# A change to a kernel

A Trainium2 kernel in raw Bass. Each change is traced through the code before it is run; then its result is given, and at the end why.

## The inputs

From the reference program:

~~~python
D_MODEL = 1024
BATCH = 1
SEQ = 256
DEPTH = 2
PLE_DIM = 256
R_HEADS = 4
R_DK = 64
R_DV = 128
R_CHUNK = 128
ROPE_BASE = 10000.0
M_HEADS = 4
M_DK = 64
M_DV = 128
M_CHUNK = 64
M_CONV = 4
AB_MIX = R_HEADS * R_DV + M_HEADS * M_DV
AB_SIZES = (R_HEADS * R_DK, R_HEADS * R_DK, R_HEADS * R_DV, R_HEADS * R_DV,
            M_HEADS * M_DK, M_HEADS * M_DK, M_HEADS * M_DV, M_HEADS * M_DV,
            M_HEADS, M_HEADS)
AB_COLS = sum(AB_SIZES)
N_HEADS = 16
N_KV_GROUPS = 2
HEAD_DIM = 64
CMP_BLOCK = 32
CMP_STRIDE = 16
CMP_HIDDEN = 256
SLC_BLOCK = 64
N_SELECT = 16
WINDOW = 512
Q_BLOCK = 128
NSA_SIZES = (N_HEADS * HEAD_DIM,) + (N_KV_GROUPS * HEAD_DIM,) * 6 + (N_HEADS * 3,)
NSA_COLS = sum(NSA_SIZES)
D_FF = 2816
FFN_CONV = 3
NEG = -1e30
BIG = 1e30
EPS = 1e-6
GRID_W = 64
CTX_LEN = 256
N_EVEN = (DEPTH + 1) // 2
N_ODD = DEPTH // 2
FOURIER_GROUPS = 4
FOURIER_GROUP_DIM = 128
FOURIER_WIDTH = FOURIER_GROUPS * FOURIER_GROUP_DIM
CONV_GROUPS = 4
CONV_WIDTH = 512
def setup_inputs(seed=0):
    out = dict(first_inputs(seed))
    for name, value in second_inputs(seed + 1).items():
        if name != "x":
            out[name + "_2"] = value
    return out
def setup_inputs(seed=0):
    import zlib
    import numpy as np
    out = dict(_drawn_inputs(seed))
    spreads = {}
    factors = {'ab_conv_b': 4.736,
     'ab_ret_norm_g': 5.344,
     'ab_ig_b': 8.0,
     'ab_m_norm_g': 5.768,
     'nsa_norm_g': 7.436,
     'nsa_q_norm_g': 8.0,
     'nsa_k_norm_g': 8.0,
     'nsa_cmp_pos_k': 8.0,
     'nsa_gate_b': 6.603,
     'ffn_norm_g': 2.882,
     'ffn_conv_b': 4.158,
     'ple_norm_g': 4.304,
     'ple_gate_norm_g': 8.0,
     'ctx_2': 13.323,
     'b_mod_2': 5.339,
     'norm_mix_g_2': 7.407,
     'norm_ffn_g_2': 36.559,
     'q_norm_g_2': 64.0,
     'k_norm_g_2': 64.0,
     'sink_logit_2': 8.0,
     'b_router_g_2': 57.612,
     'b_router_e_2': 64.0,
     'nsa_cmp_pos_v': 5.985,
     'c_ctx_2': 2.701}
    for name, (base, spread) in spreads.items():
        noise = np.random.default_rng([zlib.crc32(name.encode()), seed]).standard_normal(out[name].shape)
        drawn = base * np.exp(spread * noise) if base else spread * noise
        out[name] = __import__('jax').numpy.asarray(drawn.astype(out[name].dtype))
    for name, factor in factors.items():
        out[name] = (out[name] * factor).astype(out[name].dtype)
    return out
~~~

## The kernel

This version passes the check below. Parts that the changes do not touch are left out, as marked.

~~~python
from contextlib import ExitStack
import numpy as np
import concourse.bass as bass
from concourse import mybir
F32 = mybir.dt.float32
I32 = mybir.dt.int32
U32 = mybir.dt.uint32
ALU = mybir.AluOpType
ACT = mybir.ActivationFunctionType
AXX = mybir.AxisListType.X
P = 128
D = 1024
T = 256
KC = D // P
EPS = 1e-6
# ... lines 16 to 26 left out
def constant_table():
# ... lines 28 to 34 left out
    add("ident", np.eye(P))
    add("eps", np.full((P, 1), EPS))
# ... lines 37 to 49 left out
    inv = 10000.0 ** (-np.arange(32) / 32.0)
    inv16 = 10000.0 ** (-np.arange(16) / 16.0)
    t = np.arange(T)
    ang = (t[:, None].astype(np.float32) * inv.astype(np.float32)[None, :]).astype(np.float64)
# ... lines 54 to 82 left out
    late = ("ident", "eps", "ones", "up_to", "iota", "number_in_slot", "slot_base", "token", "axcos0", "axsin0", "band0", "axcos1", "axsin1", "band1")
# ... lines 84 to 135 left out
    def step(self, instr, *keys):
        instr.then_inc(self.sem, 1)
        self.n += 1
        for k in keys:
            assert (self.name, k) not in self.table or self.table[self.name, k] == self.n, k
            self.table[self.name, k] = self.n
        return instr
    def settle(self):
        self.eng.wait_ge(self.sem, self.n)
def build_program(nc, a, out, table, PARAM_AT, stop=None):
    ctx = ExitStack()
    with ctx:
# ... lines 148 to 151 left out
        X = sb("resid", 4 * D)[:, :].rearrange("p (t d) -> p t d", t=4)
        HTF = sb("normed_t", KC * 512)[:, :]
        HT = HTF.rearrange("p (k t) -> p k t", k=KC)
# ... lines 155 to 157 left out
        Z = sb("arena", 12288)
# ... lines 159 to 163 left out
        PS = ctx.enter_context(nc.psum_tensor("psum", [P, 8, 512], F32))
        slots = [ring[:, i * 4096:(i + 1) * 4096] for i in range(RING)]
        sems = {n: sem(f"{n}_done") for n in ("pe", "act", "dve", "pool")}
# ... lines 167 to 175 left out
        ident = cst("ident")
        def upto(who, key):
            return table.get((who, key), 1)
# ... lines 179 to 307 left out
        class Tensor:
# ... lines 309 to 312 left out
            def take(self, b, who, key):
                if b in self.banks:
                    wait(self.eng, *self.banks[b])
                self.banks[b] = (who, key)
            def idle_product(self, b, n):
                if b in self.banks:
                    wait(self.eng, *self.banks[b])
                self.eng.matmul(PS[:, b, 0:n], ident, CST[:, 0:n], start=True, stop=True)
# ... lines 321 to 338 left out
        YH = HT[:, :, 256:512]
# ... lines 340 to 363 left out
        def norm_act_tile(ac, p, name, t):
            p.step(ac.activation(XS[:, t % 2, :], X[:, t, :], ACT.Square, accum_out=SM[:, 800 + t:801 + t]))
            p.settle()
            p.step(ac.activation(SM[:, 804 + t:805 + t], SM[:, 800 + t:801 + t], ACT.Sqrt, bias=cst("eps"), scale=1.0 / D), f"{name}.rs{t}")
# ... lines 368 to 375 left out
        def norm_scale(dv, p, name, t):
            dv.wait_ge(sems["act"], upto("act", f"{name}.rs{t}"))
            p.step(dv.reciprocal(SM[:, 808 + t:809 + t], SM[:, 804 + t:805 + t]))
            p.settle()
            p.step(dv.tensor_scalar(XS[:, t % 2, :], X[:, t, :], SM[:, 808 + t:809 + t], None, ALU.mult), f"{name}.xs{t}")
        def norm_dve(dv, p, name, tiles, g, shift=None, scaled=()):
# ... lines 382 to 390 left out
        def norm_columns(dv, p, name, tiles, g, shift=None):
# ... lines 392 to 413 left out
        def norm_pe(te, name, tiles):
            for t in tiles:
                te.eng.wait_ge(sems["dve"], upto("dve", f"{name}.xs{t}"))
                for hf in range(2):
                    b = norm_bank(name, t, hf)
                    te.take(b, "act" if hf and (name, t) in SHARED else "dve", f"{name}.bank{t}{hf}")
                    for j in range(4):
                        m = te.eng.transpose(PS[:, b, P * j:P * j + P], XS[:, t % 2, 4 * hf + j::8], ident)
                    te.p.step(m, f"{name}.tr{t}{hf}")
            te.norm = name
        def rows(te, name, t, bank, reader, n=512, c0=0, src=None, tag=None, last=False, kc=KC, k0=0, within=(-1, None)):
# ... lines 425 to 430 left out
            for k in range(kc):
# ... lines 432 to 435 left out
                m = te.eng.matmul(PS[:, bank, 0:n], src[:, k0 + k, P * t:P * t + P], w[:, k, :],
                                  start=(k == 0), stop=(k == kc - 1))
            te.p.step(m, f"{name}.t{t}", *([f"{name}.used"] if last else []))
        def ab_pe(te):
# ... lines 440 to 459 left out
            for t in range(2):
                pe.wait_ge(sems["dve"], upto("dve", f"ab.rot{t}"))
                te.take(t, "act", f"ab.rt{t}")
                for c in range(4):
                    m = pe.transpose(PS[:, t, P * c:P * c + P], QKR[:, t, P * c:P * c + P], ident)
# ... lines 465 to 518 left out
            def gate_columns():
                pe.wait_ge(sems["dve"], upto("dve", "ml.rows"))
                te.take(2, "dve", "ml.cols")
                for t in range(2):
                    pe.transpose(PS[:, 2, 4 * t:4 * t + 4], gates4[:, 0 + P * t:P * t + P], ident[0:4, 0:4])
                    m = pe.transpose(PS[:, 2, 8 + 4 * t:12 + 4 * t], gates4[:, 256 + P * t:256 + P * t + P], ident[0:4, 0:4])
# ... lines 525 to 545 left out
            def mixed_turn(j, t, b):
                pe.wait_ge(sems["dve"], upto("dve", f"ab.y{j}{t}"))
                te.take(b, "dve", f"ab.yt{j}{t}")
                for c in range(4):
                    m = pe.transpose(PS[:, b, P * c:P * c + P], YTOK[:, t, 512 * j + P * c:512 * j + P * c + P], ident)
                p.step(m, f"ab.ytr{j}{t}")
            def out_half(n, t, b, j, steps):
# ... lines 553 to 555 left out
                for k in range(4 * j, 4 * j + 4):
                    for step in steps.get(k, ()):
                        step()
                    m = pe.matmul(PS[:, b, :], YH[:, k, P * t:P * t + P], w[:, k, :], start=(k == 0), stop=(k == KC - 1))
# ... lines 560 to 585 left out
        def ab_act(ac, p):
# ... lines 587 to 624 left out
            for t in range(2):
                p.step(ac.activation(RTMP[:, 2 * t:2 * t + 2, :].rearrange("p a b -> p (a b)"), PS[:, 6 + t, :], ACT.Square),
                       f"ret.sq{t}")
            ac.wait_ge(sems["dve"], upto("dve", "ret.inv"))
            p.step(ac.activation(SR[:, :, 4:8], SR[:, :, 0:4], ACT.Sqrt), "ret.rs")
# ... lines 630 to 645 left out
            for t in range(2):
                p.step(ac.activation(RTMP[:, 2 * t:2 * t + 2, :].rearrange("p a b -> p (a b)"), HM[:, t, :], ACT.Square),
                       f"ml.sq{t}")
            ac.wait_ge(sems["dve"], upto("dve", "ml.inv"))
            p.step(ac.activation(SR[:, :, 4:8], SR[:, :, 0:4], ACT.Sqrt), "ml.rs")
# ... lines 651 to 658 left out
        def head_norm_sums(dv, p, tag):
            for t in range(2):
                dv.wait_ge(sems["act"], upto("act", f"{tag}.sq{t}"))
                p.step(dv.tensor_reduce(SR2[:, t, 0:4], h4(RTMP[:, 2 * t:2 * t + 2, :].rearrange("p a b -> p (a b)")), AXX, ALU.add))
            p.settle()
            p.step(dv.tensor_scalar(SR2[:, :, 4:8], SR2[:, :, 0:4], 1.0 / P, EPS, ALU.mult, ALU.add))
            p.settle()
            p.step(dv.reciprocal(SR[:, :, 0:4], SR2[:, :, 4:8]), f"{tag}.inv")
        def head_norm_apply(dv, p, tag, src, gate, dst, key):
            dv.wait_ge(sems["act"], upto("act", f"{tag}.rs"))
# ... lines 669 to 672 left out
        def ab_dve(dv, p):
# ... lines 674 to 683 left out
            def block_sums(nm, halves=(0, 1)):
# ... lines 685 to 688 left out
                if 0 in halves:
# ... lines 690 to 692 left out
                if 1 in halves:
# ... lines 694 to 801 left out
            def mixer_columns(j):
                for t in range(2):
                    dv.wait_ge(sems["pe"], upto("pe", f"ab.ytr{j}{t}"))
                    p.step(dv.tensor_tensor(YH[:, 4 * j:4 * j + 4, P * t:P * t + P], h4(PS[:, ((6, 7), (3, 4))[j][t], :]),
# ... lines 806 to 838 left out
            p.step(dv.reciprocal(den, ab))
# ... lines 840 to 859 left out
        def mod_products(dv, p, i, first, end):
            for m_, k in MOD_PAIRS[first:end]:
# ... lines 862 to 915 left out
        AC = Z[:, 6144:6144 + 1024].rearrange("p (b t) -> p b t", b=4)
# ... lines 917 to 937 left out
        def ffn_pe(te, i):
# ... lines 939 to 952 left out
            def down(d):
                te.weights(f"ffn{i}.down{d}")
                for j in (2 * d, 2 * d + 1):
                    first = j % 2 == 0
# ... lines 957 to 962 left out
                    if first:
# ... lines 964 to 970 left out
                    if first:
# ... lines 972 to 979 left out
                    product(3, (j,), (f"ffn{i}.down{d}.used",) if not first else None)
# ... lines 981 to 1013 left out
        def ffn_act(ac, p, i, after):
# ... lines 1015 to 1021 left out
            for t in range(2):
                ac.wait_ge(sems["pe"], upto("pe", f"ple{i}.e.t{t}"))
                p.settle()
                p.step(ac.activation(EJ.rearrange("p (b n) -> p b n", b=2), PS[:, 4 + 2 * t:6 + 2 * t, :], ACT.Square,
                                     accum_out=SM[:, 890 + t:891 + t]), f"ple{i}.sq{t}")
                ac.wait_ge(sems["dve"], upto("dve", f"ple{i}.inv{t}"))
                p.step(ac.activation(SM[:, 894 + t:895 + t], SM[:, 892 + t:893 + t], ACT.Sqrt), f"ple{i}.rs{t}")
# ... lines 1029 to 1045 left out
        def ffn_dve(dv, p, i):
            norm_columns(dv, p, f"n.ffn{i}", (1,), lambda t: g_ffn[i])
            for t in range(2):
                dv.wait_ge(sems["act"], upto("act", f"ple{i}.sq{t}"))
                p.step(dv.tensor_scalar(SM[:, 896 + t:897 + t], SM[:, 890 + t:891 + t], 1.0 / D, EPS, ALU.mult, ALU.add))
                p.settle()
                p.step(dv.reciprocal(SM[:, 892 + t:893 + t], SM[:, 896 + t:897 + t]), f"ple{i}.inv{t}")
                dv.wait_ge(sems["act"], upto("act", f"ple{i}.rs{t}"))
# ... lines 1054 to 1088 left out
            for c in range(FC + 1):
                if c < FC:
                    dv.wait_ge(sems["act"], upto("act", f"ffn{i}.a{c}"))
                    acc, a_ = AC[:, c % 4, :], PS[:, c % 3, 0:256]
                    p.step(dv.scalar_tensor_tensor(out=acc[:, 1:256], in0=a_[:, 0:255], scalar=f_cw[i][1][:, c:c + 1],
                                                   in1=acc[:, 1:256], op0=ALU.mult, op1=ALU.add))
                    p.settle()
                    p.step(dv.scalar_tensor_tensor(out=acc[:, 2:256], in0=a_[:, 0:254], scalar=f_cw[i][0][:, c:c + 1],
# ... lines 1097 to 1151 left out
        def emb_turn(te, i):
# ... lines 1153 to 1155 left out
            for t in range(2):
                for k in range(2):
                    m = pe.transpose(PS[:, (7, 0)[i], 256 * k + P * t:256 * k + P * t + P], ptok[:, t, P * k:P * k + P], ident)
# ... lines 1159 to 1217 left out
                    p.settle()
                    p.step(dv.tensor_tensor(X[:, t, c], X[:, t, c], SG[:, t, c], ALU.add), f"ple{i}.res{n}{t}")
                    if i == 1 and (t, n) == (0, 0):
                        norm_columns(dv, p, "n.mix0", (2, 3), lambda t: MODC[:, 0, 1, 1, :], lambda t: MODC[:, 0, 1, 0, :])
                if i == 1:
                    dv.wait_ge(sems["pe"], upto("pe", f"n.mix0.tr{t + 2}1"))
                norm_scale(dv, p, PLE_NEXT[i], t)
        NQ = Z[:, 0:2048].rearrange("p (t n) -> p t n", t=2)
        NQT = Z[:, 2048:4096].rearrange("p (c t) -> p c t", c=8)
        NK = Z[:, 4096:5120].rearrange("p (t a g u e) -> p t a g u e", t=2, a=2, g=2, u=2)
        NB = [Z[:, o:o + 1024].rearrange("p (u n) -> p u n", u=2) for o in (0, 1024, 4096)]
# ... lines 1229 to 1234 stand in the diff
        HPART = Z[:, 8704:9216].rearrange("p (v n) -> p v n", v=2)
        HIDT = Z[:, 9216:9336].rearrange("p (v c n) -> p v c n", v=2, c=2)
        KCN = Z[0:30, 9336:9464]
        KCT = SM[:, 256:316].rearrange("p (g u n) -> p g u n", g=2, u=2)
        VC = Z[0:NC_CMP, 12102:12230].rearrange("p (g e) -> p g e", g=2)
        VB = Z[0:120, 9558:10582].rearrange("p (g h e) -> p g h e", g=2, h=8)
        SC = Z[:, 10582:11062].rearrange("p (t h n) -> p t h n", t=2, h=16)
        PCT = Z[0:120, 11062:11574].rearrange("p (t g q) -> p t g q", t=2, g=2)
        GTS = Z[:, 11574:11670].rearrange("p (t n) -> p t n", t=2)
        NMX = Z[:, 11670:11734]
        NSUM = Z[:, 11734:11798]
        NGS = Z[:, 11798:11862]
        NST = Z[:, 11862:12102]
# ... lines 1248 to 1259 left out
        def nsa_pe(te):
# ... lines 1261 to 1306 left out
                te.take(5, "dve", "nsa.vc")
                for g in range(2):
                    for c in range(2):
                        m = pe.matmul(PS[0:15, 5, 64 * g:64 * g + 64], HIDT[:, 1, c, 15 * g:15 * g + 15], w2[:, 1, c, :],
                                      start=(c == 0), stop=(c == 1))
                p.step(m, "nsa.cmpv", "nsa.c.used")
            def query_turn(n, t):
                b = 2 * t + n
                pe.wait_ge(sems["dve"], upto("dve", f"nsa.qn{n}{t}"))
                te.take(b, "dve", f"nsa.qt{n}{t}")
                for c in range(4):
                    m = pe.transpose(PS[:, b, P * c:P * c + P], NQ[:, t, 512 * n + P * c:512 * n + P * c + P], ident)
# ... lines 1319 to 1327 stand in the diff
                te.take(t, "dve", f"nsa.sc{t}")
                for c in range(8):
                    m = pe.matmul(PS[:, t, 30 * c:30 * c + 30], NQT[:, c, P * t:P * t + P], KCT[:, c // 4].rearrange("p u n -> p (u n)"),
                                  start=True, stop=True)
                p.step(m, f"nsa.cs{t}")
            def weights_turn(t):
                pe.wait_ge(sems["dve"], upto("dve", f"nsa.cp{t}"))
                te.take(2 + t, "dve", f"nsa.pct{t}")
                for g in range(2):
                    m = pe.transpose(PS[0:120, 2 + t, P * g:P * g + P], SC[:, t, 8 * g:8 * g + 8, :].rearrange("p h n -> p (h n)"), ident)
                p.step(m, f"nsa.pctr{t}")
            te.weights("nsa.q0")
# ... lines 1340 to 1366 left out
            p.step(pe.transpose(PS[:, 6, 0:30], KCN, ident[0:30, 0:30]), "nsa.kctr")
# ... lines 1368 to 1380 left out
                block_scores(1)
            rows(te, "nsa.s", 1, 5, ("dve", "nsa.kn1"), last=True, within=(4, second_scores))
            weights_turn(0)
            weights_turn(1)
            for t in range(2):
                if t == 0:
                    pe.wait_ge(sems["dve"], upto("dve", "nsa.vb"))
                pe.wait_ge(sems["dve"], upto("dve", f"nsa.pct{t}"))
                for g in range(2):
                    bank = (6, 2)[t] + g
                    te.take(bank, ("dve", "act")[t], f"nsa.oc{t}{g}")
                    for c in range(4):
# ... lines 1393 to 1400 stand in the diff
                if w < n:
                    t, c = HEADS2[w]
                    L = P * (t + 1)
                    if (t, c) == (1, 0):
                        pe.wait_ge(sems["dve"], upto("dve", "nsa.kt1"))
                    for u in range(2):
                        o, b = 64 * u, 2 * (w % 2) + u
                        te.take(b, "dve", f"nsa.m{w}{u}")
                        p.step(pe.matmul(PS[:, b, 0:2 * L].rearrange("p (a l) -> p a l", a=2), NQT[o:o + 64, c, P * t:P * t + P],
# ... lines 1410 to 1420 stand in the diff
                            m = pe.transpose(PS[:, 4 + u, P * j:P * j + P], NB[v % 3][:, u, P * j:P * j + P], ident)
                        p.step(m, f"nsa.ptr{v}{u}")
                if w >= 2:
                    v = w - 2
                    t, c = HEADS2[v]
                    gi = v // 4
                    if v % 4 == 3:
                        pe.wait_ge(sems["dve"], upto("dve", f"nsa.gs{gi}"))
                        for a_ in range(2):
                            b = 2 * ((w + 1) % 2) + a_
                            te.take(b, "act", f"nsa.bc{gi}{a_}")
                            for j in range(4):
                                for u in range(2):
                                    q = 16 * gi + 8 * a_ + 2 * j + u
                                    m = pe.matmul(PS[64 * u:64 * u + 64, b, P * j:P * j + P], NGS[:, q:q + 1].to_broadcast([P, 64]), ident,
                                                  start=True, stop=True)
                            p.step(m, f"nsa.bcp{gi}{a_}")
                    for u in range(2):
                        wait(pe, ("dve", "act")[u], f"nsa.pt{v}{u}")
                    for a_ in range(2):
                        if v % 4 == 0:
                            te.take(6 + a_, "dve", f"nsa.acc{gi}")
                        for j in range(t + 1):
                            for u in range(2):
                                o = P * ((t + 1) * a_ + j)
                                m = pe.matmul(PS[64 * u:64 * u + 64, 6 + a_, P * (c % 4):P * (c % 4) + P], NV[:, j, a_, c // 4, :],
                                              NPT[v % 2][:, u, o:o + P], start=(j == 0), stop=(j == t))
                    p.step(m, f"nsa.pv{v}")
            for t in range(2):
                pe.wait_ge(sems["dve"], upto("dve", f"nsa.y{2 * t + 1}"))
                for n in range(2):
                    rows(te, f"nsa.out{n}", t, 4 + 2 * t + n, ("dve", f"nsa.res{n}{t}"), src=YH, last=t == 1,
                         within={(1, 0): (0, lambda: emb_turn(te, 1)), (1, 1): (0, lambda: norm_pe(te, "n.ffn1", (0,)))}.get((t, n), (-1, None)))
        def nsa_act(ac, p, after):
            def squares(src, key, cols=512, rows_=P):
                p.settle()
                p.step(ac.activation(NSQ[0:rows_, 0, 0:cols], src[0:rows_, 0:cols], ACT.Square), key + ".sq")
            def root(key, o, n, rows_=P):
                ac.wait_ge(sems["dve"], upto("dve", key + ".inv"))
                p.step(ac.activation(NST[0:rows_, o:o + n], NST[0:rows_, o:o + n], ACT.Sqrt), key + ".rs")
            def queries(n, t):
# ... lines 1462 to 1465 left out
                squares(QSUM(n, t) if n or t else PS[:, 0, :], f"nsa.q{n}{t}")
                root(f"nsa.q{n}{t}", 16 * (2 * n + t), 8)
# ... lines 1468 to 1474 left out
                ac.wait_ge(sems["pe"], upto("pe", f"nsa.hidden{v}"))
                p.step(ac.activation(HPART[:, v, :], PS[:, 5 - v, 0:256], ACT.Copy), f"nsa.part{v}")
            ac.wait_ge(sems["pe"], upto("pe", "nsa.hsum"))
            p.step(ac.activation(HIDT.rearrange("p v c n -> p (v c n)"), PS[:, 7, 0:120], ACT.Gelu_apprx_tanh), "nsa.hidt")
            ac.wait_ge(sems["pe"], upto("pe", "nsa.cmpk"))
            squares(PS[:, 6, :], "nsa.kc", 64, 30)
            root("nsa.kc", 96, 1, 30)
            queries(1, 1)
            queries(0, 1)
            ac.wait_ge(sems["pe"], upto("pe", "nsa.s.t0"))
            squares(PS[:, 4, :], "nsa.k0")
# ... lines 1486 to 1498 stand in the diff
                    if w < n:
                        L = P * (HEADS2[w][0] + 1)
                        ac.wait_ge(sems["dve"], upto("dve", f"nsa.m{w}{u}"))
                        for a_ in range(2):
                            o, q = L * a_, 16 * (w // 4) + 8 * a_ + 2 * (w % 4) + u
                            p.step(ac.activation(NB[w % 3][:, u, o:o + L], NB[w % 3][:, u, o:o + L], ACT.Exp, bias=NMX[:, q:q + 1],
                                                 scale=-1.0, accum_out=NSUM[:, q:q + 1]), *([f"nsa.e{w}{u}"] if a_ else []))
                    v = w - 1
                    if u == 0 and 0 <= v < n:
                        L = P * (HEADS2[v][0] + 1)
                        ac.wait_ge(sems["pe"], upto("pe", f"nsa.ptr{v}1"))
# ... lines 1510 to 1512 left out
                if w >= 2 and (w - 2) % 4 == 3:
# ... lines 1514 to 1516 left out
                    for a_ in range(2):
                        ac.wait_ge(sems["pe"], upto("pe", f"nsa.bcp{gi}{a_}"))
                        p.step(ac.activation(NBC[:, a_, :], PS[:, 2 * ((w + 1) % 2) + a_, :], ACT.Copy), f"nsa.bc{gi}{a_}")
        def nsa_dve(dv, p):
# ... lines 1521 to 1525 left out
            def mean(key, src, ng, o, rows_=P):
                dv.wait_ge(sems["act"], upto("act", key + ".sq"))
                s = NST[0:rows_, o:o + ng]
                p.step(dv.tensor_reduce(s, src.rearrange("p (h e) -> p h e", h=ng), AXX, ALU.add))
                p.settle()
                p.step(dv.tensor_scalar(s, s, 1.0 / 64, EPS, ALU.mult, ALU.add))
                p.settle()
                p.step(dv.reciprocal(s, s), key + ".inv")
                return s
            def scale_query(n, t, s):
                dv.wait_ge(sems["act"], upto("act", f"nsa.q{n}{t}.rs"))
                p.step(dv.tensor_tensor(NQ[:, t, 512 * n:512 * n + 512].rearrange("p (h e) -> p h e", h=8),
                                        (QSUM(n, t) if n or t else PS[:, 0, :]).rearrange("p (h e) -> p h e", h=8),
                                        s.unsqueeze(2).to_broadcast([P, 8, 64]), ALU.mult), f"nsa.qn{n}{t}")
            def query_copy(n, t):
                dv.wait_ge(sems["pe"], upto("pe", f"nsa.qtr{n}{t}"))
# ... lines 1542 to 1548 stand in the diff
                    for u in range(2):
# ... lines 1550 to 1560 stand in the diff
                for g in range(2):
                    src = PS[64 * g:64 * g + 64, 6 + v, 0:T].rearrange("p (n b s) -> p n b s", b=8, s=2)
                    for s_ in range(2):
                        r = slice(64 * s_, 64 * s_ + 64)
# ... lines 1565 to 1574 stand in the diff
                p.step(dv.tensor_tensor(dst, part, PS[:, QBANK[which], :], ALU.add), key)
            def query_norm(n, t):
                scale_query(n, t, mean(f"nsa.q{n}{t}", NSQ[:, 0, :], 8, 16 * (2 * n + t)))
            p.settle()
            p.step(dv.tensor_tensor(QS[1], QA[1, 0], QA[1, 1], ALU.add))
            p.step(dv.tensor_tensor(QS[3], QA[0, 0], QA[1, 0], ALU.subtract))
            p.settle()
            p.step(dv.tensor_tensor(QS[2], QS[1], QA[0, 0], ALU.subtract))
            p.settle()
            p.step(dv.tensor_tensor(QS[4], QA[0, 1], QS[2], ALU.subtract))
            for n in range(2):
                dv.wait_ge(ring_sem[slot_of[f"nsa.q{n}"]], need[f"nsa.q{n}"])
# ... lines 1587 to 1607 left out
            s = mean("nsa.kc", NSQ[0:30, 0, 0:64], 1, 96, 30)
            dv.wait_ge(sems["act"], upto("act", "nsa.kc.rs"))
# ... lines 1610 to 1621 left out
            s = mean("nsa.q01", NSQ[:, 0, :], 8, 16)
# ... lines 1623 to 1625 left out
            st = [NST[:, 100 + 32 * t:116 + 32 * t] for t in range(2)]
# ... lines 1627 to 1630 left out
            def block_maximum(t):
                p.settle()
                p.step(dv.tensor_reduce(st[t], SC[:, t], AXX, ALU.max))
# ... lines 1634 to 1646 left out
            for t in range(2):
                gt = GTS[:, t, :].rearrange("p (h j) -> p h j", j=3)
                dv.wait_ge(sems["act"], upto("act", f"nsa.ce{t}"))
                p.step(dv.tensor_reduce(st[t], SC[:, t], AXX, ALU.add))
                p.settle()
                p.step(dv.reciprocal(st[t], st[t]))
                p.step(dv.tensor_tensor(SC[:, t], SC[:, t], cst(f"cmp_mul{t}").unsqueeze(1).to_broadcast([P, 16, 15]), ALU.mult))
                p.settle()
                p.step(dv.tensor_tensor(st[t].unsqueeze(2), st[t].unsqueeze(2), gt[:, :, 0:1], ALU.mult))
                p.settle()
                p.step(dv.tensor_tensor(SC[:, t], SC[:, t], st[t].unsqueeze(2).to_broadcast([P, 16, 15]), ALU.mult), f"nsa.cp{t}")
            def turned_weights(t):
                dv.wait_ge(sems["pe"], upto("pe", f"nsa.pctr{t}"))
# ... lines 1660 to 1671 stand in the diff
                p.settle()
                if gi == 2:
                    dv.wait_ge(sems["act"], upto("act", "nsa.oc11"))
                p.step(dv.tensor_tensor(y, y, NBC[:, a_, :].rearrange("p (c t) -> p c t", c=4), ALU.add), *([f"nsa.y{gi}"] if a_ else []))
            for w in range(n + 2):
                for u in range(2):
                    if w < n:
                        t = HEADS2[w][0]
                        L = P * (t + 1)
                        dv.wait_ge(sems["pe"], upto("pe", f"nsa.s{w}{u}"))
                        if w >= 3:
                            dv.wait_ge(sems["pe"], upto("pe", f"nsa.ptr{w - 3}{u}"))
                        for a_ in range(2):
                            o, q = L * a_, 16 * (w // 4) + 8 * a_ + 2 * (w % 4) + u
                            p.step(dv.tensor_tensor_reduce(NB[w % 3][:, u, o:o + L], PS[:, 2 * (w % 2) + u, o:o + L],
                                                           cst("causal_add")[:, P * (1 - t):256], -1.0, 3e38, ALU.add, ALU.min, NMX[:, q:q + 1]),
                                   *([f"nsa.m{w}{u}"] if a_ else []))
                    v = w - 1
                    if u == 0 and 0 <= v < n:
                        L = P * (HEADS2[v][0] + 1)
                        dv.wait_ge(sems["pe"], upto("pe", f"nsa.ptr{v}0"))
                        if v >= 2:
# ... lines 1694 to 1702 stand in the diff
                    gs = NGS[:, 16 * gi:16 * gi + 16].rearrange("p (a h) -> p a h", a=2)
                    gt = GTS[:, t, :].rearrange("p (h j) -> p j h", j=3)[:, 1:3, 8 * (gi % 2):8 * (gi % 2) + 8]
                    dv.wait_ge(sems["act"], upto("act", f"nsa.e{v}1"))
                    p.step(dv.reciprocal(NGS[:, 16 * gi:16 * gi + 16], NSUM[:, 16 * gi:16 * gi + 16]))
                    p.settle()
                    p.step(dv.tensor_tensor(gs, gs, gt, ALU.mult), f"nsa.gs{gi}")
                v = w - 2
                if v >= 0 and v % 4 == 3:
                    t, gi = HEADS2[v][0], v // 4
                    dv.wait_ge(sems["pe"], upto("pe", f"nsa.pv{v}"))
                    dv.wait_ge(sems["act"], upto("act", f"nsa.bc{gi}1"))
# ... lines 1714 to 1732 left out
        EY = Z[:, 8192:12288].rearrange("p (c t) -> p c t", c=8)
# ... lines 1734 to 1758 left out
        def em_pe(te):
            pe, p = te.eng, te.p
            def product(nm, b, left, right, key, first=True):
                for q in range(2):
                    for k in range(4):
                        m = pe.matmul(PS[:, b, 256 * q:256 * q + 256], left[:, k, P * q:P * q + P], right[:, k, :],
                                      start=first and (q, k) == (0, 0), stop=(q, k) == (1, 3), skip_group_check=not first)
                p.step(m, f"em.{nm}.{key}", *([f"em.{nm}.used"] if key == ("p4" if nm == "a" else "p3") else []))
            def first_half(nm, *products):
# ... lines 1768 to 1771 left out
                for which in products:
# ... lines 1773 to 1775 left out
                    else:
                        pe.wait_ge(sems["act"], upto("act", f"em.{nm}.v"))
                        product(nm, b, *side(w21, EA12), "p2", first=False)
            def token_rest():
# ... lines 1780 to 1791 left out
                product("a", 4, EA22, ET4["a"], "p4", first=False)
            def columns(nm):
# ... lines 1794 to 1808 left out
                product(nm, b + 2, ET4[nm], EA22, "p4", first=False)
                pe.wait_ge(sems["dve"], upto("dve", f"em.{nm}.22"))
                product(nm, b + 3, w22, ES4, "p3", first=False)
# ... lines 1812 to 1841 left out
            halves = {(1, 1): EY[:, 4:8, 0:256], (1, 2): EY[:, 0:4, 0:256], (2, 2): EY[:, 0:4, 256:512]}
            def out_product(which, q, left, right, key, first=True):
                b = OUT_BANK[which][q]
                for k in range(4):
                    m = pe.matmul(PS[:, b, :], left[:, k, P * q:P * q + P], right[:, k, :], start=first and k == 0, stop=k == 3,
                                  skip_group_check=not first)
# ... lines 1848 to 1850 left out
            for q in range(2):
                te.take(OUT_BANK[1][q], "dve", f"em.res0{q}")
                out_product(1, q, halves[1, 1], w11, (f"em.o1{q}",))
            for q in range(2):
                pe.wait_ge(sems["act"], upto("act", f"em.ov{q}"))
                out_product(1, q, halves[1, 2], w21, (f"em.o2{q}",), first=False)
# ... lines 1857 to 1866 left out
            for q in range(2):
                norm_pe(te, "n.moe0", (q,))
                pe.wait_ge(sems["dve"], upto("dve", f"em.od{q}"))
                out_product(7, q, halves[2, 2], OUT_T[4], (f"em.o4{q}",) + (("em.out0.used",) if q else ()), first=False)
# ... lines 1871 to 1901 left out
        def em_dve(dv, p):
# ... lines 1903 to 1981 left out
            halves = lambda v, c: (v[:, c:c + 2, 0:256], v[:, c:c + 2, 256:512])
            (c21, c11), (c22, c12) = halves(ECG, 0), halves(ECG, 2)
# ... lines 1984 to 1993 left out
            (y21, y11), (y22, y12) = halves(EY, 4), halves(EY, 6)
# ... lines 1995 to 2035 left out
            block_out(3, 0, OUT_W[0], 0, 1, "em.oc0")
# ... lines 2037 to 2069 left out
        def at_pe(te):
# ... lines 2071 to 2082 left out
            for t in range(2):
                for n in range(2):
# ... lines 2085 to 2087 left out
                    for c in range(4):
                        m = pe.transpose(PS[:, b, P * c:P * c + P], WQ[:, t, 512 * n + P * c:512 * n + P * c + P], ident)
                    p.step(m, f"at.qtr{n}{t}")
            for t in range(4):
                pe.wait_ge(sems["dve"], upto("dve", f"at.kr{t}"))
                te.take(4 + t, "act", f"at.kt{t}")
                for g in range(4):
                    m = pe.transpose(PS[:, 4 + t, P * g:P * g + P], WK[:, t, g].rearrange("p u e -> p (u e)"), ident)
# ... lines 2096 to 2101 left out
            for w in range(n + 2):
# ... lines 2103 to 2109 left out
                if 1 <= w < n + 1:
                    v = w - 1
                    for u in range(2):
                        pe.wait_ge(sems["act"], upto("act", f"at.e{v}{u}"))
                        te.take(4 + u, ("dve", "act")[u], f"at.pt{v}{u}")
                        for j in range(4):
                            m = pe.transpose(PS[:, 4 + u, P * j:P * j + P], WB[v % 3][:, u, P * j:P * j + P], ident)
                        p.step(m, f"at.ptr{v}{u}")
                if w >= 2:
# ... lines 2119 to 2121 left out
                    if v % 4 == 3:
# ... lines 2123 to 2125 left out
                        for j in range(4):
                            for u in range(2):
                                q = 8 * gi + 2 * j + u
                                m = pe.matmul(PS[64 * u:64 * u + 64, b, P * j:P * j + P], WSUM[:, q:q + 1].to_broadcast([P, 64]), ident,
# ... lines 2130 to 2140 left out
            for t in range(2):
                pe.wait_ge(sems["dve"], upto("dve", f"at.y{2 * t + 1}"))
                for n in range(2):
                    rows(te, f"at.out{n}", t, 4 + 2 * t + n, ("dve", f"at.res{n}{t}"), src=YH, last=t == 1,
                         within=(0 if n and t else -1, lambda: norm_pe(te, "n.moe1", (0,))))
        def at_act(ac, p):
            def squares(bank, key, cols):
                p.settle()
                p.step(ac.activation(WSQ[:, 0:cols], PS[:, bank, 0:cols], ACT.Square), key + ".sq")
                ac.wait_ge(sems["dve"], upto("dve", key + ".inv"))
            for n, t in AT_QUERIES:
                ac.wait_ge(sems["pe"], upto("pe", f"at.q{n}.t{t}"))
                squares(at_bank(n, t), f"at.q{n}{t}", 512)
                o = 8 * (2 * n + t)
                p.step(ac.activation(WST[:, o:o + 8], WST[:, o:o + 8], ACT.Sqrt), f"at.q{n}{t}.rs")
            for t in range(4):
                ac.wait_ge(sems["pe"], upto("pe", f"at.kv.t{t}"))
                squares(4 + t, f"at.k{t}", 256)
                o = 32 + 4 * t
                p.step(ac.activation(WST[:, o:o + 4], WST[:, o:o + 4], ACT.Sqrt), f"at.k{t}.rs")
            for t in range(4):
                ac.wait_ge(sems["pe"], upto("pe", f"at.ktr{t}"))
                p.step(ac.activation(WKT[:, :, P * t:P * t + P], PS[:, 4 + t, :].rearrange("p (g t) -> p g t", g=4), ACT.Copy), f"at.kt{t}")
# ... lines 2164 to 2187 left out
        def at_dve(dv, p):
# ... lines 2189 to 2193 left out
            def head_norm(key, src, ng, o, g, free):
                dv.wait_ge(sems["act"], upto("act", key + ".sq"))
                s = WST[:, o:o + ng]
                p.step(dv.tensor_reduce(s, WSQ[:, 0:64 * ng].rearrange("p (h e) -> p h e", h=ng), AXX, ALU.add))
                p.settle()
                p.step(dv.tensor_scalar(s, s, 1.0 / 64, EPS, ALU.mult, ALU.add))
                p.settle()
                p.step(dv.reciprocal(s, s), key + ".inv")
                dv.wait_ge(sems["act"], upto("act", key + ".rs"))
# ... lines 2203 to 2246 left out
            for w in range(n + 2):
# ... lines 2248 to 2268 left out
                if 0 <= v < n and v % 4 == 3:
# ... lines 2270 to 2274 left out
                    p.step(dv.reciprocal(gs, gs), f"at.gs{gi}")
                v = w - 2
                if v >= 0 and v % 4 == 3:
# ... lines 2278 to 2280 left out
                    p.step(dv.tensor_tensor(YH[:, 4 * (gi % 2):4 * (gi % 2) + 4, P * (gi // 2):P * (gi // 2) + P],
# ... lines 2282 to 2309 left out
        class Experts:
            def __init__(self, layer, nt, following):
# ... lines 2312 to 2371 left out
                self.halves = nt // 2
                self.CT = R[:, 400:400 + 32 * (nt + self.halves)].rearrange("p (t e) -> p t e", e=NE)
                first_at = R[:, 592:600] if nt == 4 else DEAD[:, 3520:3584]
                self.FIRST = first_at.rearrange("p (c t h) -> p c t h", t=nt, h=self.lanes)
                by_half = lambda o: R[:, o:o + NE * self.halves].rearrange("p (h e) -> p h e", e=NE)
# ... lines 2377 to 2476 left out
            def sp(self, sp, tiles):
                for n in range(self.ns):
                    self.load_weights(sp, n)
                for first in range(self.ns, self.ns + 4, self.lanes):
                    for part in range(3):
                        for n in range(first, first + self.lanes):
# ... lines 2483 to 2513 left out
            def pe_turn(self, te, c):
# ... lines 2515 to 2529 left out
                for hf in range(2):
                    for j in range(4):
                        m = pe.transpose(PS[:, hf, P * j:P * j + P], XG[:, b, 512 * hf + P * j:512 * hf + P * j + P], ident)
# ... lines 2533 to 2541 left out
            def pe_first(self, te):
                pe, p, L = te.eng, te.p, self.L
                for hf in range(2):
# ... lines 2545 to 2550 left out
                    p.step(m, f"{L}.first{hf}")
                for hf in range(2):
                    pe.wait_ge(sems["act"], upto("act", f"{L}.rows{hf}"))
                    for j in range(4):
                        m = pe.transpose(PS[:, hf, P * j:P * j + P], FIRST_ROWS[:, 512 * hf + P * j:512 * hf + P * j + P], ident)
# ... lines 2556 to 2578 left out
            def pe_out(self, te, c):
# ... lines 2580 to 2582 left out
                if ending:
                    pe.matmul(PS[:, 6, 0:384], ident, CST[:, 0:384], start=True, stop=True)
                pe.wait_ge(sems["dve"], upto("dve", f"{L}.prod.{c}"))
                for j in range(4):
                    m = pe.transpose(PS[:, 4, P * j:P * j + P], HP[:, j::4], ident)
# ... lines 2588 to 2590 left out
                if ending:
                    pe.matmul(PS[:, 6, 0:384], ident, CST[:, 0:384], start=True, stop=True)
# ... lines 2593 to 2604 left out
                if ending:
# ... lines 2606 to 2609 left out
                    te.eng.matmul(PS[:, 4, 0:384], ident, CST[:, 0:384], start=True, stop=True)
# ... lines 2611 to 2664 left out
            def pe(self, te):
# ... lines 2666 to 2675 left out
                def token_rows(t):
                    pe.wait_ge(sems["dve"], upto("dve", f"n.{L}.ht{t}"))
                    for hf in range(2):
                        b = 2 * (t % 2) + hf
                        te.take(b, "act", f"{L}.xm{t}{hf}")
                        for j in range(4):
                            m = pe.transpose(PS[:, b, P * j:P * j + P], normed(f"n.{L}", t)[:, 4 * hf + j, :], ident)
# ... lines 2683 to 2714 left out
                ones, blocks = cst("ones")[:, 0:P], PS[:, b, 0:32 * (nt + self.halves)].rearrange("p (t e) -> p t e", e=NE)
# ... lines 2716 to 2739 left out
                for c in range(self.groups):
# ... lines 2741 to 2747 left out
                    if (c, self.nt) == (self.groups - 1, 2):
                        for _ in range(8):
                            pe.matmul(PS[:, 6, :], ident, CST[:, 0:512], start=True, stop=True)
# ... lines 2751 to 2759 left out
                with pe.If(n > 0):
# ... lines 2761 to 2763 left out
                    with pe.Fori(0, n) as j:
# ... lines 2765 to 2773 left out
                        for i in range(4):
                            m = pe.transpose(PS[:, 1, P * i:P * i + P], OXA[:, P * i:P * i + P], ident)
# ... lines 2776 to 2784 left out
                        for i in range(4):
                            m = pe.transpose(PS[:, 4, P * i:P * i + P], OH13[:, i::4], ident)
# ... lines 2787 to 2794 left out
                        for t in range(self.nt):
                            m = pe.transpose(PS[:, 3, P * t:P * t + P], OSG[:, t].rearrange("p d r -> p (d r)"), ident)
# ... lines 2797 to 2808 left out
                if self.nt == 4:
# ... lines 2810 to 2812 left out
                    for _ in range(3):
                        pe.matmul(PS[:, self.spread_bank(last, 0, 1), :], ident, CST[:, 0:512], start=True, stop=True)
# ... lines 2815 to 2822 left out
            def act(self, ac, p, after):
# ... lines 2824 to 2843 left out
                for hf in range(2 if self.nt == 4 else 0):
                    ac.wait_ge(sems["pe"], upto("pe", f"{L}.first{hf}"))
# ... lines 2846 to 2889 left out
            def dve(self, dv, p):
# ... lines 2891 to 2902 left out
                p.step(dv.memset(self.CT[:, nt:nt + self.halves, :], 0.0))
# ... lines 2904 to 2910 left out
                do(dv.tensor_reduce(self.gm, gl, AXX, ALU.max))
                do(dv.tensor_tensor(self.GO, gl, bc(self.gm, 4), ALU.is_equal))
                do(dv.scalar_tensor_tensor(out=self.GO, in0=self.GO, scalar=-64.0, in1=i4, op0=ALU.mult, op1=ALU.add))
                do(dv.tensor_reduce(self.tmp, self.GO, AXX, ALU.min))
# ... lines 2915 to 2955 left out
                do(dv.tensor_reduce(self.rk, self.TM, AXX, ALU.add))
                p.step(in_slots(self.HR, self.rk), f"{L}.hot")
                p.step(dv.tensor_copy(self.CNT, PS[:, 4, 32 * nt:32 * (nt + self.halves)].rearrange("p (h e) -> p h e", e=NE)), f"{L}.rk")
# ... lines 2959 to 2967 left out
                do(dv.tensor_reduce(self.gv, self.G2, AXX, ALU.add))
                do(dv.reciprocal(self.gv, self.gv))
                dv.wait_ge(sems["act"], upto("act", f"{L}.dexp"))
                do(dv.tensor_scalar(self.tmp, self.g0, 1.0, None, ALU.add))
                do(dv.reciprocal(self.tmp, self.tmp))
# ... lines 2973 to 2992 left out
                every = [P, self.halves, 4, NE]
# ... lines 2994 to 2998 left out
                do(dv.tensor_reduce(self.st, self.TM, AXX, ALU.add))
# ... lines 3000 to 3007 left out
                for first in range(0, blocks, 16):
                    do(dv.tensor_tensor(self.EC, self.END[0:1].unsqueeze(1).to_broadcast([1, 16, 32]),
                                        iota[0:1, first:first + 16].unsqueeze(2).to_broadcast([1, 16, 32]), ALU.is_le))
                    do(dv.tensor_reduce(self.EO[:, first:first + 16], self.EC, AXX, ALU.add))
# ... lines 3012 to 3281 left out
~~~

## The check

Each version is built for the chip and then run in the instruction-level simulator with its race detector on. The run must end, and the outputs must be finite and agree with the reference within bounds. A version can fail by a data race, a semaphore race, a deadlock, NaN or inf, wrong values, a read of memory that it has not written, or a refusal by the build. The simulator fills memory that was never written with NaN and refuses most reads of bytes that still belong to an earlier tile. The race detector takes semaphore waits and drains, with what follows from them, as order. Queue order serves between TensorE's matmuls and transposes, except in the row-tile case below; on another engine it does not order a compute instruction's write after an earlier compute instruction's read, whatever the distance. It also counts as data races, when nothing orders them, two engines on one PSUM bank and 32-partition quadrant, reads included; two matmuls from different row tiles of one tiling mode into one bank and quadrant; and two Pool instructions in which different Q7 cores both read or both write the same 16 partitions, the cores being counted from each operand's start partition. A wait on an engine's compute instruction covers its earlier compute instructions. Most reads of SBUF or PSUM bytes last written under another tensor's name are refused, padding included.

## Change 1, to the kernel above

~~~diff
--- before.py
+++ after.py
@@ -1229,6 +1229,8 @@
         NV = Z[:, 5120:5632].rearrange("p (t a g e) -> p t a g e", t=2, a=2, g=2)
         NKT = Z[:, 5632:6656].rearrange("p (c t) -> p c t", c=4)
         NSQ = Z[:, 6656:7680].rearrange("p (b n) -> p b n", b=2)
+        NSQ_K1 = Z[:, 7168:7680]
+        KEYS_T = lambda t, a_: PS[:, 4 + a_, 256:512] if t else PS[:, 4, 256 * a_:256 * a_ + 256]
         NPT = [Z[:, o:o + 1024].rearrange("p (u n) -> p u n", u=2) for o in (6656, 7680)]
         NBC = Z[:, 8704:9728].rearrange("p (a n) -> p a n", a=2)
         BLK = Z[:, 7680:8704].rearrange("p (v l c) -> p v l c", v=2, l=16)
@@ -1319,9 +1321,10 @@
                 p.step(m, f"nsa.qtr{n}{t}")
             def key_turn(t):
                 pe.wait_ge(sems["dve"], upto("dve", f"nsa.kn{t}"))
-                te.take(4 + 2 * t, "dve", f"nsa.kt{t}")
+                if t == 0:
+                    te.take(4, "dve", "nsa.kt0")
                 for c in range(4):
-                    m = pe.transpose(PS[:, 4 + 2 * t, P * c:P * c + P], NK[:, t, c // 2, c % 2].rearrange("p u e -> p (u e)"), ident)
+                    m = pe.transpose(KEYS_T(t, c // 2)[:, P * (c % 2):P * (c % 2) + P], NK[:, t, c // 2, c % 2].rearrange("p u e -> p (u e)"), ident)
                 p.step(m, f"nsa.ktr{t}")
             def block_scores(t):
                 pe.wait_ge(sems["dve"], upto("dve", ("nsa.qt10", "nsa.qt01")[t]))
@@ -1393,8 +1396,7 @@
                         m = pe.matmul(PS[:, bank, P * c:P * c + P], VB[:, g, 2 * c:2 * c + 2].rearrange("p h e -> p (h e)"), PCT[:, t, g, :],
                                       start=True, stop=True)
                     p.step(m, f"nsa.cpv{t}{g}")
-                    if (t, g) == (1, 0):
-                        key_turn(0)
+            key_turn(0)
             pe.wait_ge(sems["dve"], upto("dve", "nsa.kt0"))
             n = len(HEADS2)
             for w in range(n + 2):
@@ -1410,11 +1412,12 @@
                                          NKT[o:o + 64, c // 4:4:2, 0:L], start=True, stop=True), f"nsa.s{w}{u}")
                 if w == 1:
                     te.idle_product(4, 512)
-                    key_turn(1)
                 if 1 <= w < n + 1:
                     v = w - 1
                     t, c = HEADS2[v]
                     for u in range(2):
+                        if (v, u) == (0, 1):
+                            key_turn(1)
                         pe.wait_ge(sems["act"], upto("act", f"nsa.e{v}{u}"))
                         te.take(4 + u, ("dve", "act")[u], f"nsa.pt{v}{u}")
                         for j in range(2 * (t + 1)):
@@ -1486,13 +1489,12 @@
             for t in range(2):
                 ac.wait_ge(sems["dve"], upto("dve", f"nsa.sub{t}"))
                 p.step(ac.activation(SC[:, t], SC[:, t], ACT.Exp), f"nsa.ce{t}")
-            root("nsa.k0", 64, 8)
             ac.wait_ge(sems["pe"], upto("pe", "nsa.s.t1"))
-            squares(PS[:, 5, :], "nsa.k1")
+            p.step(ac.activation(NSQ_K1, PS[:, 5, :], ACT.Square), "nsa.k.sq")
+            root("nsa.k", 64, 16)
             for g in range(2):
                 ac.wait_ge(sems["pe"], upto("pe", f"nsa.cpv1{g}"))
                 p.step(ac.activation(YH[:, 4 * g:4 * g + 4, P:2 * P], PS[:, 2 + g, :].rearrange("p (c t) -> p c t", c=4), ACT.Copy), f"nsa.oc1{g}")
-            root("nsa.k1", 80, 8)
             n = len(HEADS2)
             for w in range(n + 2):
                 for u in range(2):
@@ -1542,7 +1544,7 @@
                 p.step(dv.tensor_scalar(NQT[:, 4 * n:4 * n + 4, P * t:P * t + P], PS[:, 2 * t + n, :].rearrange("p (c t) -> p c t", c=4),
                                         prm("nsa_qg"), 0.125, ALU.mult, ALU.mult), f"nsa.qt{n}{t}")
             def scale_keys(t, s):
-                dv.wait_ge(sems["act"], upto("act", f"nsa.k{t}.rs"))
+                dv.wait_ge(sems["act"], upto("act", "nsa.k.rs"))
                 s = s.rearrange("p (a j g) -> p a j g", a=2, j=2)
                 src = PS[:, 4 + t, :].rearrange("p (a j g e) -> p a j g e", a=2, j=2, g=2)
                 for a_ in range(2):
@@ -1550,11 +1552,10 @@
                         p.step(dv.tensor_tensor(NK[:, t, a_, :, u, :], src[:, a_, 0], s[:, a_, 0].unsqueeze(2).to_broadcast([P, 2, 64]),
                                                 ALU.mult))
                 p.step(dv.tensor_copy(NV[:, t], src[:, :, 1]), f"nsa.kn{t}")
-            def key_copy(t):
+            def key_copy(t, halves=(0, 1)):
                 dv.wait_ge(sems["pe"], upto("pe", f"nsa.ktr{t}"))
-                for a_ in range(2):
-                    p.step(dv.tensor_scalar(NKT[:, 2 * a_:2 * a_ + 2, P * t:P * t + P],
-                                            PS[:, 4 + 2 * t, 256 * a_:256 * a_ + 256].rearrange("p (c t) -> p c t", c=2),
+                for a_ in halves:
+                    p.step(dv.tensor_scalar(NKT[:, 2 * a_:2 * a_ + 2, P * t:P * t + P], KEYS_T(t, a_).rearrange("p (c t) -> p c t", c=2),
                                             prm(f"nsa_kg{1 + a_}"), None, ALU.mult), *([f"nsa.kt{t}"] if a_ else []))
             def blocks(v):
                 dv.wait_ge(sems["pe"], upto("pe", f"nsa.c{v}"))
@@ -1565,10 +1566,20 @@
                         for j in range(2):
                             p.step(dv.tensor_copy(BLK[r, v, 8 * j:8 * j + 8, 15 * g:15 * g + 15].rearrange("p b n -> p n b"),
                                                   src[:, j:j + NC_CMP, :, s_]), *([f"nsa.blk{v}"] if (g, s_, j) == (1, 1, 1) else []))
-            def compressed_copy():
-                for g in range(2):
-                    dv.wait_ge(sems["pe"], upto("pe", f"nsa.cpv0{g}"))
-                    p.step(dv.tensor_copy(YH[:, 4 * g:4 * g + 4, 0:P], PS[:, 6 + g, :].rearrange("p (c t) -> p c t", c=4)), f"nsa.oc0{g}")
+            def compressed_copy(g):
+                dv.wait_ge(sems["pe"], upto("pe", f"nsa.cpv0{g}"))
+                p.step(dv.tensor_copy(YH[:, 4 * g:4 * g + 4, 0:P], PS[:, 6 + g, :].rearrange("p (c t) -> p c t", c=4)), f"nsa.oc0{g}")
+            def key_mean():
+                s = NST[:, 64:80]
+                dv.wait_ge(sems["act"], upto("act", "nsa.k0.sq"))
+                p.step(dv.tensor_reduce(s[:, 0:8], NSQ[:, 0, :].rearrange("p (h e) -> p h e", h=8), AXX, ALU.add))
+                dv.wait_ge(sems["act"], upto("act", "nsa.k.sq"))
+                p.step(dv.tensor_reduce(s[:, 8:16], NSQ_K1.rearrange("p (h e) -> p h e", h=8), AXX, ALU.add))
+                p.settle()
+                p.step(dv.tensor_scalar(s, s, 1.0 / 64, EPS, ALU.mult, ALU.add))
+                p.settle()
+                p.step(dv.reciprocal(s, s), "nsa.k.inv")
+                return s[:, 0:8], s[:, 8:16]
             def summed(which, dst, part, key):
                 dv.wait_ge(sems["pe"], upto("pe", f"nsa.p{which}"))
                 p.settle()
@@ -1660,12 +1671,11 @@
                 p.step(dv.tensor_copy(PCT[:, t], PS[0:120, 2 + t, 0:256].rearrange("p (g q) -> p g q", g=2)), f"nsa.pct{t}")
             turned_weights(0)
             turned_weights(1)
-            s = mean("nsa.k0", NSQ[:, 0, :], 8, 64)
-            scale_keys(0, s)
+            first, second = key_mean()
+            scale_keys(0, first)
+            compressed_copy(0)
             key_copy(0)
-            compressed_copy()
-            s = mean("nsa.k1", NSQ[:, 0, :], 8, 80)
-            p.settle()
+            compressed_copy(1)
             n = len(HEADS2)
             def gated_sum(gi, a_):
                 y = YH[:, 4 * (gi % 2):4 * (gi % 2) + 4, P * (gi // 2):P * (gi // 2) + P]
@@ -1694,9 +1704,9 @@
                             dv.wait_ge(sems["pe"], upto("pe", f"nsa.pv{v - 2}"))
                         p.step(dv.tensor_copy(NPT[v % 2][:, 0, 0:2 * L], PS[:, 4, 0:2 * L]), f"nsa.pt{v}0")
                 if w == 0:
-                    scale_keys(1, s)
-                if w == 1:
-                    key_copy(1)
+                    scale_keys(1, second)
+                if w in (2, 3):
+                    key_copy(1, (w - 2,))
                 v = w - 1
                 if 0 <= v < n and v % 4 == 3:
                     t, gi = HEADS2[v][0], v // 4
~~~

### Trace

**Step 1. The diff, hunk by hunk.**
- Names: `NSQ_K1` is Z 7168:7680. `KEYS_T(0, a_)` is bank 4, columns 256·a_ on. `KEYS_T(1, a_)` is bank 4 + a_, columns 256:512.
- `key_turn`: `te.take` only for t = 0; turn 1 goes to banks 4 and 5 instead of bank 6.
- After the cpv loop: `key_turn(0)` comes after all four products.
- PE head loop: `key_turn(1)` moves between u = 0 and u = 1 of v = 0, at w = 1.
- ACT: k0 and k1 share one root over NST 64:80; key `nsa.k.sq`.
- `scale_keys` waits on `nsa.k.rs`; `key_copy` gains `halves`.
- DVE: `compressed_copy(g)` is split, `key_mean` is new, and `key_copy(1)` runs half 0 at w = 2, half 1 at w = 3.

**Step 2. The joined norm.** ACT squares bank 5 into NSQ_K1 after `nsa.s.t1`. The removed `squares` carried a settle; is it needed? The k0 square wrote Z 6656:7168 and this one writes 7168:7680, so the two outputs do not overlap. DVE waits `nsa.k0.sq`, reduces; waits `nsa.k.sq`, reduces; settles; scales; settles; takes the reciprocal in place. NST 64:80 was already the pair 64:72 and 80:88 before; the new 16 columns end at 80, below 96. Each reduce reads a region its own square wrote, and `root("nsa.k", 64, 16)` waits for `.inv`. Values are the same as before.

**Step 3. Can the new order deadlock?** ACT stops in `root("nsa.k")` until DVE reaches `key_mean`, after `turned_weights(1)`. Those need `nsa.pctr1`, which PE issues after `cp1`, which needs `ce1`, already issued on ACT. PE's cpv products for t = 1 take banks 2 and 3, last read by DVE, so they need nothing from the stopped ACT; the ACT copies `oc1g` come after the root. DVE then runs scale_keys(0), copy(0) after `cpv00`, key_copy(0) after `ktr0`. PE issues `ktr0` after `cpv11`, needing `kn0`, and `te.take(4, ...)` needs bank 4's earlier reader. No cycle appears in the printed lines.

**Step 4. NK beneath NB[2].** Both occupy Z 4096:5120. Formerly `key_copy(1)` at w = 1 waited `ktr1` before `m20`. Does `m20` at w = 2 now overwrite NK while PE turns it? DVE waits `nsa.s20` first, and PE issues that at w = 2, after `ktr1` at w = 1. A wait covers PE's earlier instructions. Ordered.

**Step 5. NPT over the squares.** NPT[0] is Z 6656:7680. DVE's `pt00` writes 6656:7168, and ACT's `pt01` writes 7168:7680. DVE's reduces were followed by `p.settle()` and `nsa.k.inv`, which ACT waited for. Ordered on both engines.

**Step 6. Bank 4 at w = 1.** PE's order there is:
- s10 and s11 into banks 2 and 3;
- `te.idle_product(4, 512)`, after bank 4's last reader `kt0`;
- u = 0: wait `e00`, `te.take(4, "dve", "nsa.pt00")`, two transposes into bank 4 columns 0:256, step `ptr00`;
- u = 1: `key_turn(1)`: wait `kn1`, then c = 0, 1 into bank 4 columns 256:512, c = 2, 3 into bank 5 columns 256:512, step `ktr1`.

DVE at w = 1: m10, then `dv.wait_ge(sems["pe"], upto("pe", "nsa.ptr00"))`, then `tensor_copy(NPT[0][:, 0, 0:256], PS[:, 4, 0:256])`, step `pt00`.

Is that DVE read ordered against the c = 0, 1 transposes? The read starts once `ptr00` is counted. The transposes wait only for `kn1`, which DVE stepped at w = 0, before the read. `key_turn(1)` calls no `take` and so never waits for `pt00`. DVE does not wait for `ktr1` before the read either; its wait is met by the smaller count of `ptr00`. Nothing orders the two.

The columns are disjoint, 0:256 against 256:512, but both lie in bank 4 on all 128 partitions. The Trainium skill's PSUM page says collisions go by bank × 32-partition quadrant, also at disjoint columns, and that the rule is to guard by bank, not by address. This is a PSUM bank conflict.

**Step 7. Is the next trip guarded?** At w = 2 PE takes bank 4 again, waiting `pt00`, and writes `ptr10`. DVE runs m20, `pt10`, m21, then `key_copy(1, (0,))`, reading bank 4 columns 256:512. At w = 3 PE waits `e20` (from m20) and `pt10`, then writes `ptr20` into bank 4. Both waits point to DVE work before the key copy, which comes after m21. The waits of s30 and s31 reach only m10 and m11. The pv0 product waits `pt00` and `pt01`, no later. So the key copy's read also races with the `ptr20` write.

**Step 8. Bank 5.** `kn1` closes the old reader of bank 5 before `key_turn(1)` writes it. DVE reads columns 256:512 at w = 3 through `key_copy(1, (1,))`. ACT's reader of bank 5 is `pt{v}1`, and PE's take of bank 5 waits only for that. With DVE past `ptr20`, ACT's read of `ptr21` in the same bank has no order against DVE's key copy, nor does PE's later `ptr31`. The exact ACT copy stands in left-out lines; the take naming "act" for u = 1 shows the reader.

**Step 9. Values.** For t = 0 heads the transposes fill columns 0:256 only, so key data at 256:512 survives. `kt1` is stepped at w = 3, and PE needs it only at the first t = 1 head. The values would be right; only the bank sharing is at fault.

**Step 10. Weighing.** No deadlock, stale operand or wrong number was found. The bank 4 conflict of step 6 comes first: DVE reads for `pt00` while PE turns the second keys, and both are released by about the same event. Steps 7 and 8 add further unordered pairs in banks 4 and 5. The race detector should report a PSUM data race.

Verdict before the run: it fails with a data race (chance of passing: 4 in 100).

### Result

The version failed with a data race.

~~~text
PsumBankConflict: PSUM bank conflict (core 0): PE WRITE(psum) and the earlier DVE READ(psum) both use PSUM bank 4, partitions 0-31, and nothing orders them: the earlier instruction is DVE instruction #523 and engine PE is only synchronized with DVE instructions through #518.
Prior Instruction I-3223 : DVE TensorCopy wait:S[pe_done]>=152 out=[dt.float32@arena_set+6656:[[12288, 128], [1, 256]]] in=[dt.float32@psum_set+2048:[[4096, 128], [1, 256]]]  update:S[dve_done]++1
Current Instruction I-7109 :  PE Matmult wait:S[dve_done]>=514 out=[dt.float32@psum_set+2304:[[4096, 128], [1, 128]]] in=[dt.float32@consts_set:[[9687, 128], [1, 128]], dt.float32@arena_set+4608:[[12288, 128], [1, 128]]] start_tensor_calc=True stop_tensor_calc=True is_transpose=True tile_size=(128, 128) tile_position=(0, 0) 
~~~

## Trying a fix

Step 6 found this: DVE #523 is `pt00`, reading psum 2048, bank 4 column 0; the PE write to 2304 is `key_turn(1)`, c = 0, column 256. Steps 7 and 8 name its siblings. The turn must take banks 4 and 5, and `key_copy(1)` must finish before either is refilled.

~~~diff
--- before.py
+++ after.py
@@ -1322,6 +1322,6 @@
             def key_turn(t):
                 pe.wait_ge(sems["dve"], upto("dve", f"nsa.kn{t}"))
-                if t == 0:
-                    te.take(4, "dve", "nsa.kt0")
+                for b in ((4,), (4, 5))[t]:
+                    te.take(b, "dve", f"nsa.kt{t}")
                 for c in range(4):
                     m = pe.transpose(KEYS_T(t, c // 2)[:, P * (c % 2):P * (c % 2) + P], NK[:, t, c // 2, c % 2].rearrange("p u e -> p (u e)"), ident)
@@ -1706,6 +1706,6 @@
                 if w == 0:
                     scale_keys(1, second)
-                if w in (2, 3):
-                    key_copy(1, (w - 2,))
+                if w == 1:
+                    key_copy(1)
                 v = w - 1
                 if 0 <= v < n and v % 4 == 3:
~~~

The take of bank 4 waits for `pt00`, that of bank 5 for `kn1`. The next takes, before `ptr01` and `ptr10`, wait for `kt1`, which follows both key reads. At w = 1 DVE reaches `key_copy(1)` after m11, which needs only s11, already issued, so no cycle appears; ACT's `pt01` follows `ptr01` and so `kt1`. The remaining risk is a left-out line with another reader, or a second race in the joined norm. Chance of passing: 88 in 100.

The patched version passed the check.

The run confirms that neither the reported pair nor a further race remains in the simulator; the patched version was not run on a chip. The patch cures the fault by real order and keeps the second keys in banks 4 and 5. It gives up the key copy's split over w = 2 and 3, and `ptr01` now waits for `kt1`. That bank 5's take waits for `kn1` rests on left-out lines of `rows`. Neither edit was tested alone.

## Why change 1 failed

The deciding rule is the PSUM page's and the check's: two engines are kept apart by bank and quadrant, and disjoint columns do not separate them. On a chip this can raise `PSUM_COLLISION` and give the reader wrong data: real harm, though not run there. Before the change, turn 1 stood in bank 6, and its `te.take` and the later take for `nsa.acc0` guarded that bank.

The trace in hindsight. The forecast was right, and step 6 decided it with the exact pair.

Step 2 is false in "NST 64:80 was already the pair 64:72 and 80:88 before": the old ranges were 64:72 and 80:88, and 64:80 is new. Step 5 is false in "DVE's `pt00` writes 6656:7168": 2·L is 256, so it writes 6656:6912. The range 7168:7680 given there for ACT's `pt01` is likely too wide in the same way: at 256 columns it would end at 7424, though that copy's line is left out. None of these touches the verdict.

The further races of steps 7 and 8 were not reported. The patched version closes them as well, since both halves are copied by `nsa.kt1`, and the next takes of banks 4 and 5 wait for it. Step 8 rested on a left-out ACT copy; step 9's head order rests on the left-out `HEADS2`.

To carry over. When a PE write is moved into the unused columns of a PSUM bank that another engine reads on the same 32-partition quadrants, check that it is ordered after that bank's latest reader, and that the bank's next writer is ordered after the new data's reader. Disjoint columns do not help, and a write that skips `take` needs that order from some other wait.
